# Staging and splitting of down-projection operands: loads separated from splits, batched in threes, and queued behind PSUM evictions

A Trainium2 kernel in Tile, reviewed for correctness before it was run.

## The reference

~~~python
import math
import jax, jax.numpy as jnp
from jax import lax
import numpy as np
D_MODEL = 1024
BATCH = 1
SEQ = 1024
DEPTH = 2
N_META = 16
N_MIXERS = 2
N_A_LAYERS = (DEPTH + 1) // 2
N_B_LAYERS = DEPTH // 2
SC_WIDTH = 3
D_RNN = 1280
RG_BLOCKS = 10
RG_BLOCK_DIM = D_RNN // RG_BLOCKS
RG_CONV_WIDTH = 4
RG_C = 8.0
D_FF = 2816
FFN_CONV_WIDTH = 3
RMS_EPS = 1e-6
kernel_name = "hybrid_shortconv_rglru_convffn"
def rms_norm(x, g):
    xf = x.astype(jnp.float32)
    var = jnp.mean(xf * xf, axis=-1, keepdims=True)
    return (xf * lax.rsqrt(var + RMS_EPS) * g.astype(jnp.float32)).astype(x.dtype)
def causal_dwconv(x, w):
    k_width = w.shape[0]
    t_len = x.shape[1]
    xp = jnp.pad(x, ((0, 0), (k_width - 1, 0), (0, 0)))
    y = xp[:, 0:t_len] * w[0]
    for k in range(1, k_width):
        y = y + xp[:, k:k + t_len] * w[k]
    return y
def short_conv_mixer(x, w_in, conv_w, w_out):
    h = jnp.einsum('btd,de->bte', x, w_in)
    b_gate, c_gate, v = jnp.split(h, 3, axis=-1)
    u = causal_dwconv(c_gate * v, conv_w)
    return jnp.einsum('btd,de->bte', b_gate * u, w_out)
def _lin_rec_combine(left, right):
    a_l, b_l = left
    a_r, b_r = right
    return a_l * a_r, a_r * b_l + b_r
def rglru_block(x, w_in, conv_w, conv_b, w_gate_a, b_gate_a, w_gate_x, b_gate_x, lam, w_out):
    bsz, t_len, _ = x.shape
    h = jnp.einsum('btd,de->bte', x, w_in)
    g_branch, r_branch = jnp.split(h, 2, axis=-1)
    gate = jax.nn.gelu(g_branch, approximate=True)
    u = causal_dwconv(r_branch, conv_w) + conv_b
    ub = u.reshape(bsz, t_len, RG_BLOCKS, RG_BLOCK_DIM)
    r = jax.nn.sigmoid(jnp.einsum('btki,kij->btkj', ub, w_gate_a).reshape(bsz, t_len, D_RNN) + b_gate_a)
    i = jax.nn.sigmoid(jnp.einsum('btki,kij->btkj', ub, w_gate_x).reshape(bsz, t_len, D_RNN) + b_gate_x)
    log_a = -RG_C * r.astype(jnp.float32) * jax.nn.softplus(-lam.astype(jnp.float32))
    a = jnp.exp(log_a)
    mult = jnp.sqrt(-jnp.expm1(2.0 * log_a))
    b = mult * (i * u).astype(jnp.float32)
    _, hs = lax.associative_scan(_lin_rec_combine, (a, b), axis=1)
    y = hs.astype(x.dtype) * gate
    return jnp.einsum('bte,ed->btd', y, w_out)
def conv_gated_mlp(x, w_up, conv_w, w_down):
    h = jnp.einsum('btd,df->btf', x, w_up)
    h = causal_dwconv(h, conv_w)
    g, v = jnp.split(h, 2, axis=-1)
    return jnp.einsum('btf,fd->btd', jax.nn.silu(g) * v, w_down)
def setup_inputs(seed: int = 0) -> dict:
    key = jax.random.key(seed)
    ks = jax.random.split(key, 24)
    f32 = jnp.float32
    D = D_MODEL
    def nrm(k, shape, scale):
        return jax.random.normal(k, shape, f32) * scale
    x = jax.random.normal(ks[0], (BATCH, SEQ, D), f32)
    meta_tokens = nrm(ks[1], (N_META, D), 1.0)
    norm_mix_g = 1.0 + nrm(ks[2], (DEPTH, D), 0.01)
    norm_ffn_g = 1.0 + nrm(ks[3], (DEPTH, D), 0.01)
    final_norm_g = 1.0 + nrm(ks[4], (D,), 0.01)
    sc_w_in = nrm(ks[5], (N_A_LAYERS, D, 3 * D), D ** -0.5)
    sc_conv_w = nrm(ks[6], (N_A_LAYERS, SC_WIDTH, D), SC_WIDTH ** -0.5)
    sc_w_out = nrm(ks[7], (N_A_LAYERS, D, D), D ** -0.5)
    rg_w_in = nrm(ks[8], (N_B_LAYERS, D, 2 * D_RNN), D ** -0.5)
    rg_conv_w = nrm(ks[9], (N_B_LAYERS, RG_CONV_WIDTH, D_RNN), RG_CONV_WIDTH ** -0.5)
    rg_conv_b = nrm(ks[10], (N_B_LAYERS, D_RNN), 0.01)
    rg_w_gate_a = nrm(ks[11], (N_B_LAYERS, RG_BLOCKS, RG_BLOCK_DIM, RG_BLOCK_DIM), RG_BLOCK_DIM ** -0.5)
    rg_b_gate_a = nrm(ks[12], (N_B_LAYERS, D_RNN), 0.01)
    rg_w_gate_x = nrm(ks[13], (N_B_LAYERS, RG_BLOCKS, RG_BLOCK_DIM, RG_BLOCK_DIM), RG_BLOCK_DIM ** -0.5)
    rg_b_gate_x = nrm(ks[14], (N_B_LAYERS, D_RNN), 0.01)
    a_c = jax.random.uniform(ks[15], (N_B_LAYERS, D_RNN), f32, 0.9, 0.999)
    a_base = a_c ** (1.0 / RG_C)
    rg_lambda = jnp.log(a_base) - jnp.log1p(-a_base)
    rg_w_out = nrm(ks[16], (N_B_LAYERS, D_RNN, D), D_RNN ** -0.5)
    ffn_w_up = nrm(ks[17], (DEPTH, D, 2 * D_FF), D ** -0.5)
    ffn_conv_w = nrm(ks[18], (DEPTH, FFN_CONV_WIDTH, 2 * D_FF), FFN_CONV_WIDTH ** -0.5)
    ffn_w_down = nrm(ks[19], (DEPTH, D_FF, D), D_FF ** -0.5)
    return {"x": x, "meta_tokens": meta_tokens, "norm_mix_g": norm_mix_g,
            "norm_ffn_g": norm_ffn_g, "final_norm_g": final_norm_g,
            "sc_w_in": sc_w_in, "sc_conv_w": sc_conv_w, "sc_w_out": sc_w_out,
            "rg_w_in": rg_w_in, "rg_conv_w": rg_conv_w, "rg_conv_b": rg_conv_b,
            "rg_w_gate_a": rg_w_gate_a, "rg_b_gate_a": rg_b_gate_a,
            "rg_w_gate_x": rg_w_gate_x, "rg_b_gate_x": rg_b_gate_x,
            "rg_lambda": rg_lambda, "rg_w_out": rg_w_out,
            "ffn_w_up": ffn_w_up, "ffn_conv_w": ffn_conv_w, "ffn_w_down": ffn_w_down}
def reference(x, meta_tokens, norm_mix_g, norm_ffn_g, final_norm_g,
              sc_w_in, sc_conv_w, sc_w_out,
              rg_w_in, rg_conv_w, rg_conv_b, rg_w_gate_a, rg_b_gate_a,
              rg_w_gate_x, rg_b_gate_x, rg_lambda, rg_w_out,
              ffn_w_up, ffn_conv_w, ffn_w_down):
    bsz = x.shape[0]
    meta = jnp.broadcast_to(meta_tokens.astype(x.dtype)[None], (bsz, N_META, x.shape[-1]))
    h = jnp.concatenate([meta, x], axis=1)
    for layer in range(DEPTH):
        hn = rms_norm(h, norm_mix_g[layer])
        j = layer // N_MIXERS
        if layer % N_MIXERS == 0:
            mix = short_conv_mixer(hn, sc_w_in[j], sc_conv_w[j], sc_w_out[j])
        else:
            mix = rglru_block(hn, rg_w_in[j], rg_conv_w[j], rg_conv_b[j],
                              rg_w_gate_a[j], rg_b_gate_a[j], rg_w_gate_x[j], rg_b_gate_x[j],
                              rg_lambda[j], rg_w_out[j])
        h = h + mix
        h = h + conv_gated_mlp(rms_norm(h, norm_ffn_g[layer]), ffn_w_up[layer],
                               ffn_conv_w[layer], ffn_w_down[layer])
    out = rms_norm(h, final_norm_g)
    return out[:, N_META:]
_first_inputs = setup_inputs
def setup_inputs(seed=0):
    import zlib
    import numpy as np
    out = dict(_first_inputs(seed))
    spreads = {}
    factors = {}
    for name, (base, spread) in spreads.items():
        noise = np.random.default_rng([zlib.crc32(name.encode()), seed]).standard_normal(out[name].shape)
        drawn = base * np.exp(spread * noise) if base else spread * noise
        out[name] = __import__('jax').numpy.asarray(drawn.astype(out[name].dtype))
    for name, factor in factors.items():
        out[name] = (out[name] * factor).astype(out[name].dtype)
    return out
_narrow_inputs = setup_inputs
def setup_inputs(seed=0):
    out = dict(_narrow_inputs(seed))
    wider = {'norm_mix_g': 4.14,
     'norm_ffn_g': 8.22,
     'final_norm_g': 6.48,
     'rg_b_gate_a': 12.0,
     'rg_b_gate_x': 12.0}
    for name, times in wider.items():
        mean = out[name].mean()
        out[name] = (mean + times * (out[name] - mean)).astype(out[name].dtype)
    return out
_drawn_inputs = setup_inputs
def setup_inputs(seed=0):
    import zlib
    import numpy as np
    out = dict(_drawn_inputs(seed))
    spreads = {}
    factors = {'rg_b_gate_a': 7.842, 'rg_b_gate_x': 4.965}
    for name, (base, spread) in spreads.items():
        noise = np.random.default_rng([zlib.crc32(name.encode()), seed]).standard_normal(out[name].shape)
        drawn = base * np.exp(spread * noise) if base else spread * noise
        out[name] = __import__('jax').numpy.asarray(drawn.astype(out[name].dtype))
    for name, factor in factors.items():
        out[name] = (out[name] * factor).astype(out[name].dtype)
    return out
~~~

## The kernel before

This version passed the check below.

~~~python
from contextlib import ExitStack
import concourse.bass as bass
import concourse.tile as tile
from concourse import mybir
from concourse._compat import with_exitstack
FP32 = mybir.dt.float32
F32R = mybir.dt.float32r
AF = mybir.ActivationFunctionType
ALU = mybir.AluOpType
ENG = mybir.EngineType
P = 128
D = 1024
KD = D // P
N_META = 16
SEQ = 1024
T = SEQ + N_META
D_RNN = 1280
NR = D_RNN // P
D_FF = 2816
NF = D_FF // P
EPS = 1e-6
ALL = (0, 260)
TAIL = (8, 258)
OUT = (N_META, 256)
ORDER = (1, 2, 6, 5, 7, 4, 3)
NJ = KD // 2
SC_GROUPS = (8,)
RG_GROUPS = (5, 5)
FF_GROUPS = ((9, 7, 6), (9, 10, 3))
PLAIN = {("sc_w_in", 0): 2, ("ffn_w_up", 0): 1, ("rg_w_in", 0): 1, ("ffn_w_up", 1): 1}
LAST = ("ffn_w_down", 1, 2)
PIECE = 4
def sc_units():
    out = []
    for i in range(0, KD, 2):
        out += [("cv", i, KD + i, 2 * KD + i), ("cv", i + 1, KD + i + 1, 2 * KD + i + 1), ("b", i, i, i + 1)]
    return out
def rg_units():
    return [("rg", i, NR + i, i) for i in range(NR)]
def ff_units():
    return [("ff", i, i, NF + i) for i in range(NF)]
def unit_block(name, layer, m0, m1, plain):
    quads = [[(2 * j + 1, m0), (2 * j + 1, m1), (2 * j, m1), (2 * j, m0)] for j in range(NJ)]
    if plain:
        return (name, layer, [t for q in quads for t in q])
    return (name, layer, [q[i] for i in range(4) for q in quads])
def unit_order(u0, n):
    out = [(u0, 1)]
    for u in range(u0, n):
        out += [(u, p) for p in (2, 6, 5, 7)]
        if u < n - 1:
            out.append((u + 1, 1))
        out += [(u, p) for p in (4, 3)]
    return out
def down_block(name, layer, groups, g):
    k0, n = sum(groups[:g]), groups[g]
    ks = range(k0, k0 + n)
    if (name, layer, g) == LAST:
        return (name, layer, [(k, m) for m in range(KD) for k in ks])
    return (name, layer, [(k, m + i) for m in range(0, KD, 2) for k in ks for i in range(2)])
def stages():
    return [
        ("sc_w_in", 0, sc_units(), PLAIN["sc_w_in", 0], "sc_w_out", SC_GROUPS),
        ("ffn_w_up", 0, ff_units(), PLAIN["ffn_w_up", 0], "ffn_w_down", FF_GROUPS[0]),
        ("rg_w_in", 0, rg_units(), PLAIN["rg_w_in", 0], "rg_w_out", RG_GROUPS),
        ("ffn_w_up", 1, ff_units(), PLAIN["ffn_w_up", 1], "ffn_w_down", FF_GROUPS[1]),
    ]
def plan():
    out = []
    for name, layer, units, n_plain, down, groups in stages():
        out += [unit_block(name, layer, m0, m1, u < n_plain) for u, (_, _, m0, m1) in enumerate(units)]
        if name == "rg_w_in":
            out += [("gates", i, [None, None]) for i in range(NR)]
        for g in range(len(groups)):
            out.append(down_block(down, layer, groups, g))
    return out
def block_cols(b):
    return len(b[2]) * P
SMALL = {}
def _lay_out_small():
    at = 0
    for name, n in (
        ("g_mix0", KD), ("g_ffn0", KD), ("g_mix1", KD), ("g_ffn1", KD), ("g_fin", KD),
        ("sc_conv", 3 * KD), ("ff_conv0", 6 * NF), ("ff_conv1", 6 * NF), ("rg_conv", 4 * NR),
        ("rg_conv_b", NR), ("b_a", NR), ("b_x", NR), ("lam", NR),
    ):
        SMALL[name] = (at, n)
        at += n
    return at
N_SMALL = _lay_out_small()
@with_exitstack
def trunk_kernel(ctx: ExitStack, tc: tile.TileContext, xt: bass.AP, small: bass.AP, ws: bass.AP, out: bass.AP):
    nc = tc.nc
    keep = ctx.enter_context(tc.tile_pool(name="keep", bufs=1))
    wpool = ctx.enter_context(tc.tile_pool(name="wpool", bufs=2))
    xpool = ctx.enter_context(tc.tile_pool(name="xpool", bufs=28))
    rpool = ctx.enter_context(tc.tile_pool(name="rpool", bufs=9))
    dram = ctx.enter_context(tc.tile_pool(name="dram", bufs=1, space=bass.MemoryType.DRAM))
    psum = ctx.enter_context(tc.tile_pool(name="psum", bufs=4, space=bass.MemoryType.PSUM))
    ctx.enter_context(tc.manual_schedule(engines={ENG.PE}))
    def banks():
        return psum.tile([P, 2, 512], FP32, tag="ps", name="ps")
    def row(name, dtype=FP32):
        return rpool.tile([P, T], dtype, tag="row", name=name, padded_shape=[P, T + 4])
    def wide_row(name):
        return rpool.tile([P, T + 4], FP32, tag="row", name=name)
    def half(t, off, tok, s):
        a, n = tok
        return t[:, off + a:off + a + 4 * n].rearrange("p (b s n) -> p b s n", b=2, s=2)[:, :, s, :]
    def flat(t, n):
        return t[:, :2 * n].rearrange("p (b n) -> p b n", b=2)
    cv = keep.tile([P, N_SMALL], FP32, name="cv")
    nc.scalar.dma_start(cv, small)
    def col(name, i):
        at, n = SMALL[name]
        return cv[:, at + i:at + i + 1]
    ones = keep.tile([P, P], F32R, name="ones")
    nc.gpsimd.memset(ones.bitcast(FP32), 1.0 / D)
    eps = keep.tile([P, 1], FP32, name="eps")
    nc.gpsimd.memset(eps, EPS)
    rn = keep.tile([P, T], FP32, name="rn")
    sp8 = keep.tile([P, NR], FP32, name="sp8")
    nsp8 = keep.tile([P, NR], FP32, name="nsp8")
    def softplus_lam():
        with tc.tile_pool(name="lamp", bufs=1) as lp:
            at, n = SMALL["lam"]
            lam = cv[:, at:at + n]
            z = lp.tile([P, NR], FP32, name="z")
            w = lp.tile([P, NR], FP32, name="w")
            w2 = lp.tile([P, NR], FP32, name="w2")
            acc = lp.tile([P, NR], FP32, name="lacc")
            nc.vector.scalar_tensor_tensor(z, lam, -1.0, lam, op0=ALU.mult, op1=ALU.max)
            nc.scalar.activation(z, z, AF.Exp, scale=-1.0)
            nc.vector.tensor_scalar_add(w, z, 2.0)
            nc.vector.reciprocal(w, w)
            nc.vector.tensor_mul(w, w, z)
            nc.vector.tensor_mul(w2, w, w)
            nc.vector.tensor_scalar(acc, w2, 2.0 / 17.0, 2.0 / 15.0, op0=ALU.mult, op1=ALU.add)
            for d in (13.0, 11.0, 9.0, 7.0, 5.0, 3.0, 1.0):
                nc.vector.tensor_mul(acc, acc, w2)
                nc.vector.tensor_scalar_add(acc, acc, 2.0 / d)
            nc.vector.tensor_mul(acc, acc, w)
            nc.vector.tensor_scalar(w2, lam, -1.0, 0.0, op0=ALU.mult, op1=ALU.max)
            nc.vector.tensor_add(acc, acc, w2)
            nc.vector.tensor_scalar_mul(sp8, acc, 8.0)
            nc.vector.tensor_scalar_mul(nsp8, acc, -8.0)
    blocks = plan()
    offsets = [0]
    for b in blocks:
        offsets.append(offsets[-1] + P * block_cols(b))
    index = {}
    for q, b in enumerate(blocks):
        index.setdefault((b[0], b[1]), []).append(q)
    def block(q):
        return ws[offsets[q]:offsets[q + 1]].rearrange("(p n) -> p n", p=P)
    C = NJ * P
    def fetch(q, at, n):
        raw = wpool.tile([P, C], FP32, tag="wraw", name="wraw", bufs=5)
        nc.sync.dma_start(raw[:, :n], block(q)[:, at:at + n])
        return raw
    def split_weights(src, n):
        hi = wpool.tile([P, C], F32R, tag="whi", name="whi", bufs=6)
        lo = wpool.tile([P, C], F32R, tag="wlo", name="wlo", bufs=6)
        nc.scalar.copy(hi[:, :n], src)
        nc.vector.tensor_sub(lo[:, :n], src, hi[:, :n].bitcast(FP32))
        return hi, lo
    def staging(tag):
        return wpool.tile([P, T], FP32, tag=tag, name=tag, bufs=1)
    def plain_piece(q, at, n):
        state = {}
        def load():
            state["raw"] = fetch(q, at, n)
        return load, lambda: split_weights(state["raw"][:, :n], n)
    def raw_piece(q, at, n):
        state = {}
        def load():
            state["raw"] = wpool.tile([P, n], FP32, tag="wgate", name="wgate", bufs=2)
            nc.sync.dma_start(state["raw"], block(q)[:, at:at + n])
        return load, lambda: state["raw"]
    def unit_pieces(q):
        st = {}
        def load(p):
            if p == 1:
                st[11] = fetch(q, 3 * C, C)
                st["s13"] = staging("s13")
                nc.sync.dma_start(st["s13"][:, :2 * C], block(q)[:, 2 * C:4 * C])
                nc.gpsimd.dma_start(st["s13"][:, :2 * C], block(q)[:, C:3 * C], accum_op=ALU.add)
            elif p == 2:
                st[12] = fetch(q, 0, C)
            elif p == 4:
                st[22] = fetch(q, C, C)
        def make(p):
            if p == 6:
                s24 = st["s24"] = staging("s24")
                nc.vector.tensor_add(s24[:, :C], st["s13"][:, :C], st[11])
                nc.vector.tensor_add(s24[:, C:2 * C], s24[:, :C], st[12])
            src = {
                1: lambda: st[11], 2: lambda: st[12], 4: lambda: st[22],
                5: lambda: st["s13"][:, :C], 7: lambda: st["s13"][:, C:2 * C],
                6: lambda: st["s24"][:, :C], 3: lambda: st["s24"][:, C:2 * C],
            }[p]()
            return split_weights(src, C)
        return {p: (lambda p=p: load(p), lambda p=p: make(p)) for p in ORDER}
    program = []
    def step(pieces, fn):
        program.append((pieces, fn))
    def hook(fn):
        program.append((None, fn))
    def run():
        pieces = []
        for ps, _ in program:
            pieces += [p for p in ps or () if p not in pieces]
        made, state = {}, {"loaded": 0, "made": 0}
        def ahead(i, last, loads=9, makes=6):
            while state["loaded"] < min(max(i + loads, last + 1), len(pieces)):
                pieces[state["loaded"]][0]()
                state["loaded"] += 1
            while state["made"] < min(max(i + makes, last + 1), len(pieces)):
                p = pieces[state["made"]]
                made[p] = p[1]()
                state["made"] += 1
        for q, (ps, fn) in enumerate(program):
            if ps is None:
                fn()
                continue
            if ps:
                at = [pieces.index(p) for p in ps]
                ahead(min(at), max(at), *((3, 2) if min(at) < NJ - 1 else (5, 5) if min(at) < NJ else ()))
            fn(*[made[p] for p in ps])
    def square(h, m, tok, sq=None):
        a, e = tok[0], tok[0] + 4 * tok[1]
        if m == 0:
            nc.scalar.activation(rn[:, a:e], h[:, a:e], AF.Square)
            return
        sq = row("sq") if sq is None else sq
        nc.scalar.activation(sq[:, a:e], h[:, a:e], AF.Square)
        nc.vector.tensor_add(rn[:, a:e], rn[:, a:e], sq[:, a:e])
    def temp(dtype=FP32):
        return wpool.tile([P, 2 * ALL[1]], dtype, tag="tt", name="tt", bufs=3)
    def add_norm(tok, after=None):
        a0, n = tok
        for b in range(2):
            parts = {}
            a = a0 + 2 * n * b
            def first(a=a, parts=parts):
                ah, al = temp(F32R), temp(F32R)
                nc.scalar.copy(ah[:, :2 * n], rn[:, a:a + 2 * n])
                nc.vector.tensor_sub(al[:, :2 * n], rn[:, a:a + 2 * n], ah[:, :2 * n].bitcast(FP32))
                parts["x"] = ah, al
            def second(a=a, parts=parts):
                ps = banks()
                for s in range(2):
                    for q, x in enumerate(parts["x"]):
                        nc.tensor.matmul(ps[:, s, :n], lhsT=ones, rhs=x[:, s * n:(s + 1) * n], start=(q == 0), stop=(q == 1))
                r = rn[:, a:a + 2 * n]
                nc.scalar.activation(r.rearrange("p (s n) -> p s n", s=2), ps[:, :, :n], AF.Sqrt, bias=eps)
                nc.vector.reciprocal(r, r)
                if after is not None:
                    after(a, a + 2 * n)
            hook(first)
            step((), second)
    X = {}
    def split_x(src, n):
        t = xpool.tile([P, 4 * ALL[1]], F32R, tag="x", name="x")
        hi, lo = t[:, :2 * n], t[:, 2 * ALL[1]:2 * ALL[1] + 2 * n]
        nc.scalar.copy(flat(hi, n), src)
        nc.vector.tensor_sub(flat(lo, n), src, flat(hi, n).bitcast(FP32))
        return hi, lo
    def quarters(h0, h1, tok):
        return [half(h, 0, tok, s) for h in (h0, h1) for s in range(2)]
    def plain_operands(j, h0, h1, tok, gain):
        n = tok[1]
        for i, (p, b) in enumerate(zip((1, "12", 2, 3), quarters(h0, h1, tok))):
            g = col(gain, 2 * j + i // 2)
            t = xpool.tile([P, 4 * ALL[1]], F32R, tag="x", name="x")
            hi, lo = X[p, j] = t[:, :2 * n], t[:, 2 * ALL[1]:2 * ALL[1] + 2 * n]
            nc.scalar.activation(flat(hi, n), b, AF.Copy, scale=g)
            nc.vector.scalar_tensor_tensor(flat(lo, n), b, g, flat(hi, n).bitcast(FP32), op0=ALU.mult, op1=ALU.subtract)
    def apply_gain(j, h0, h1, tok, gain):
        a, e = tok[0], tok[0] + 4 * tok[1]
        for m, h in ((2 * j, h0), (2 * j + 1, h1)):
            nc.scalar.activation(h[:, a:e], h[:, a:e], AF.Copy, scale=col(gain, m))
    def sum_operands(j, h0, h1, tok):
        n = tok[1]
        b11, b12, b21, b22 = quarters(h0, h1, tok)
        t1, t2 = flat(temp(), n), flat(temp(), n)
        nc.vector.tensor_sub(t1, b11, b12)
        nc.vector.scalar_tensor_tensor(t2, t1, -1.0, b22, op0=ALU.mult, op1=ALU.subtract)
        X[6, j] = split_x(t2, n)
        X[5, j] = split_x(t1, n)
        t3 = flat(temp(), n)
        nc.vector.tensor_sub(t3, b22, b12)
        X[7, j] = split_x(t3, n)
        t4 = flat(temp(), n)
        nc.vector.scalar_tensor_tensor(t4, t2, -1.0, b21, op0=ALU.mult, op1=ALU.subtract)
        X[4, j] = split_x(t4, n)
    def up(name, layer, units, tok, n_plain, new_out, finish, between=lambda u: None, in_last=(), n_late=0, before_pair=lambda j: None, after_plain=lambda js: None):
        a, n = tok
        bank, outs = {}, {}
        qs = index[name, layer]
        def plain_unit(u, j, w):
            for m, b in ((0, 0), (0, 1), (1, 0), (1, 1)):
                if j == 0:
                    bank[u, m, b] = banks()
                ps = bank[u, m, b]
                t = slice(b * n, (b + 1) * n)
                for s in range(2):
                    k = 0
                    for odd in range(2):
                        c = ((3, 0), (2, 1))[m][odd]
                        hi, lo = (x[:, c * P:(c + 1) * P] for x in w)
                        xh, xl = X[((1, "12"), (2, 3))[odd][s], j]
                        for wt, x in ((hi, xh), (hi, xl), (lo, xh)):
                            nc.tensor.matmul(
                                ps[:, s, :n], lhsT=wt, rhs=x[:, t],
                                start=(j == 0 and k == 0), stop=(j == NJ - 1 and k == 5),
                            )
                            k += 1
                if j == NJ - 1:
                    with tc.high_priority():
                        if u not in outs:
                            outs[u] = [new_out(u, 0), new_out(u, 1)]
                        to, off = outs[u][m]
                        to = to[:, off + a + 2 * b * n:off + a + 2 * (b + 1) * n].rearrange("p (s n) -> p s n", s=2)
                        nc.scalar.activation(to, ps[:, :, :n], AF.Copy, scale=(1.0, -1.0)[m])
                        del bank[u, m, b]
        def product(u, p, w):
            which = {1: "a", 6: "a", 7: "a", 4: "a", 2: "b", 5: "c", 3: "c"}[p]
            first, last = p in (1, 2, 5), p in (4, 2, 3)
            if first:
                bank[u, which] = banks()
            ps = bank[u, which]
            hi, lo = w
            for j in range(NJ):
                c = slice(j * P, (j + 1) * P)
                xh, xl = X[p, j]
                for b in range(2):
                    t = slice(b * n, (b + 1) * n)
                    for r, (wt, x) in enumerate(((hi, xh), (hi, xl), (lo, xh))):
                        nc.tensor.matmul(
                            ps[:, b, :n], lhsT=wt[:, c], rhs=x[:, t],
                            start=(first and j == 0 and r == 0), stop=(last and j == NJ - 1 and r == 2),
                            skip_group_check=True,
                        )
            with tc.high_priority():
                take(u, p)
        def take(u, p):
            def quarter(m, s):
                t, off = outs[u][m]
                return half(t, off, tok, s)
            ga, gb, gc = (bank[u, k][:, :, :n] if (u, k) in bank else None for k in "abc")
            if p == 1:
                outs[u] = [new_out(u, 0)]
                nc.scalar.copy(quarter(0, 0), ga)
            elif p == 2:
                nc.vector.tensor_add(quarter(0, 0), gb, quarter(0, 0))
            elif p == 6:
                nc.scalar.copy(quarter(0, 1), ga)
            elif p == 7:
                outs[u].append(new_out(u, 1))
                nc.scalar.copy(quarter(1, 1), ga)
                nc.vector.tensor_add(quarter(1, 1), gc, quarter(1, 1))
            elif p == 4:
                nc.scalar.copy(quarter(1, 0), ga)
            elif p == 3:
                nc.vector.tensor_add(quarter(0, 1), gc, quarter(0, 1))
        def finish_unit(u):
            for k in "abc":
                bank.pop((u, k), None)
            finish(u, *(t for t, _ in outs.pop(u)))
        for u in range(n_plain):
            for j in range(NJ):
                if u == 0:
                    hook(lambda j=j: before_pair(j))
                step((plain_piece(qs[u], j * C, C),), lambda w, u=u, j=j: plain_unit(u, j, w))
                if u == 0 and j == NJ - 1:
                    hook(lambda: after_plain(range(2)))
                if u == n_plain - 1 and j == NJ // 2 - 1 and u:
                    hook(lambda: after_plain(range(2, NJ)))
        pieces = {u: unit_pieces(qs[u]) for u in range(n_plain, len(units))}
        calls = list(in_last)
        spots = (2, 6, 5, 7, 4, 3)[-len(calls):]
        for u, p in unit_order(n_plain, len(units)):
            step((pieces[u][p],), lambda w, u=u, p=p: product(u, p, w))
            if u == len(units) - 1 and p in spots and len(calls) > n_late:
                hook(calls.pop(0))
            if (u, p) == (n_plain, 6):
                yield
                for v in range(n_plain):
                    between(v)
                    hook(lambda v=v: finish_unit(v))
            if p == 3:
                between(u)
                hook(lambda u=u: finish_unit(u))
        for c in calls:
            hook(c)
    def down(name, layer, groups, zd, tok, residual, ready, at=lambda g, m: None):
        a, n = tok
        e = a + 4 * n
        z, h = {}, {}
        starts = [sum(groups[:g]) for g in range(len(groups) + 1)]
        def bring(k):
            which = k % 3
            s = row("zs") if which == 2 else staging(("s13", "s24")[which])
            nc.gpsimd.dma_start(s[:, a:e], zd[k][:, a:e])
            hi = xpool.tile([P, 4 * ALL[1]], F32R, tag="x", name="zh")
            lo = xpool.tile([P, 4 * ALL[1]], F32R, tag="x", name="zl")
            nc.scalar.copy(hi[:, a:e], s[:, a:e])
            nc.vector.tensor_sub(lo[:, a:e], s[:, a:e], hi[:, a:e].bitcast(FP32))
            z[k] = hi, lo
        def bring_some(ks):
            return lambda: [bring(k) for k in ks]
        def products(ps, w, g, c):
            t = slice(a + c * n, a + (c + 1) * n)
            for i, (hi, lo, at_) in enumerate(w):
                zh, zl = z[starts[g] + i]
                k = slice(at_ * P, (at_ + 1) * P)
                for r, (wt, x) in enumerate(((hi, zh), (hi, zl), (lo, zh))):
                    nc.tensor.matmul(ps, lhsT=wt[:, k], rhs=x[:, t], start=(i == 0 and r == 0), stop=(i == len(w) - 1 and r == 2))
        ps_of = {}
        def pair(g, m, c, w):
            k1 = groups[g]
            for i in range(c, min(c + 2, k1)):
                zh, zl = z[starts[g] + i]
                for r in range(2):
                    k = slice((2 * (i - c) + r) * P, (2 * (i - c) + r + 1) * P)
                    for b in range(2):
                        if i == 0:
                            ps_of[r, b] = banks()
                        if i == k1 - 1 and g == b == 0:
                            h[m + r] = row("h")
                        ps = ps_of[r, b]
                        for s in range(2):
                            t = slice(a + (2 * b + s) * n, a + (2 * b + s + 1) * n)
                            for q, (wt, x) in enumerate(((0, zh), (0, zl), (1, zh))):
                                nc.tensor.matmul(
                                    ps[:, s, :n], lhsT=w[wt][:, k], rhs=x[:, t],
                                    start=(i == 0 and q == 0), stop=(i == k1 - 1 and q == 2),
                                )
                        if i == k1 - 1:
                            t = h[m + r][:, a + 2 * b * n:a + 2 * (b + 1) * n].rearrange("p (s n) -> p s n", s=2)
                            with tc.high_priority():
                                if g:
                                    nc.vector.tensor_add(t, ps[:, :, :n], t)
                                else:
                                    nc.vector.tensor_copy(t, ps[:, :, :n])
                    if i == k1 - 1 and g == 0:
                        nc.gpsimd.dma_start(h[m + r][:, a:e], residual(m + r)[:, a:e], accum_op=ALU.add)
                    if i == k1 - 1 and g == len(groups) - 1:
                        ready(m + r, h)
        def last_in_chunks(g, *parts):
            k = groups[g]
            w = [(hi, lo, c) for hi, lo in parts for c in range(PIECE)]
            root = give = None
            for c in range(4):
                t = slice(a + c * n, a + (c + 1) * n)
                for m in range(KD):
                    if m == 4 and c:
                        root()
                        if c < 3:
                            give()
                    ps = banks()
                    products(ps[:, 0, :n], w[m * k:(m + 1) * k], g, c)
                    with tc.high_priority():
                        nc.vector.tensor_add(h[m][:, t], ps[:, 0, :n], h[m][:, t])
                    if c == 3 and m == KD - 1:
                        last_give = give
                    root, give = ready(m, h, c, t) or (root, give)
            root()
            last_give()
            give()
        def steps():
            for g, k in enumerate(groups):
                q = index[name, layer][g]
                if (name, layer, g) == LAST:
                    step(tuple(plain_piece(q, c * C, C) for c in range(k * KD // PIECE)), lambda *w, g=g: last_in_chunks(g, *w))
                    break
                new = list(range(starts[g + 1], starts[g + 2])) if g + 1 < len(groups) else []
                spare = new[:14 - k]
                new = new[14 - k:]
                for m in range(0, KD, 2):
                    for c in range(0, k, 2):
                        w = min(2, k - c) * 2 * P
                        step((plain_piece(q, (m * k + 2 * c) * P, w),), lambda w, g=g, m=m, c=c: pair(g, m, c, w))
                        if m > 0 and spare:
                            hook(bring_some([spare.pop(0)]))
                        if m == KD - 2:
                            hook(bring_some(new[:2]))
                            new = new[2:]
                    if m == KD - 2:
                        hook(bring_some(new))
                    at(g, m)
        first = list(range(groups[0]))
        return steps, [bring_some(first[i:i + 2]) for i in range(0, len(first), 2)]
    def conv(t, cin, off, wname, at, taps, a, e):
        for k in range(taps - 2, -1, -1):
            s = off - (taps - 1) + k
            nc.vector.scalar_tensor_tensor(
                t[:, a:e], cin[:, a + s:e + s], col(wname, at + k), t[:, a:e], op0=ALU.mult, op1=ALU.add
            )
    def spilled(name, n):
        return [dram.tile([P, T], FP32, name=f"{name}{i}") for i in range(n)]
    def next_operands(hd, tok, gain):
        a, e = tok[0], tok[0] + 4 * tok[1]
        def ready(m, h):
            nc.sync.dma_start(hd[m][:, a:e], h[m][:, a:e])
            j = m // 2
            pair = (j, h[m - 1], h[m], tok) if m % 2 else None
            if m == KD - 1:
                plain_operands(*pair, gain)
            square(h[m], m, tok)
            if m % 2 and m < KD - 1:
                plain_operands(*pair, gain)
            if m in (1, 3):
                apply_gain(*pair, gain)
                sum_operands(*pair)
            if m == KD - 1:
                for j in (NJ - 2, NJ - 1):
                    pair = j, h[2 * j], h[2 * j + 1], tok
                    apply_gain(*pair, gain)
                    sum_operands(*pair)
        return ready
    rn2 = {}
    h0 = {}
    def first_operands(j):
        for m in range(2 * j, 2 * j + 2):
            h0[m] = row("h")
            nc.sync.dma_start(h0[m], xt[:, m, :])
        plain_operands(j, h0[2 * j], h0[2 * j + 1], ALL, "g_mix0")
    def first_rest(js):
        if 0 in js:
            for m in range(KD):
                square(h0[m], m, ALL, staging(("s13", "s24")[m % 2]))
        for j in js:
            pair = j, h0[2 * j], h0[2 * j + 1], ALL
            apply_gain(*pair, "g_mix0")
            sum_operands(*pair)
    def sc_out(u, m):
        if sc_units()[u][0] == "b" or m == 0:
            return row("c"), 0
        t = wide_row("cin")
        nc.gpsimd.memset(t[:, :2], 0.0)
        return t, 2
    zd0 = spilled("zsc", KD)
    us = {}
    def sc_finish(u, t0, t1):
        kind, i = sc_units()[u][:2]
        if kind == "cv":
            c, cin = t0, t1[:, 2:T + 2]
            nc.vector.scalar_tensor_tensor(cin, c, -1.0, cin, op0=ALU.mult, op1=ALU.mult)
            nc.vector.tensor_mul(cin, cin, rn2[0])
            nc.scalar.activation(c, cin, AF.Copy, scale=col("sc_conv", 3 * i + 2))
            conv(c, t1, 2, "sc_conv", 3 * i, 3, 0, T)
            nc.vector.tensor_mul(c, c, rn)
            us[i] = c
            return
        for k, (t, sign) in enumerate(((t0, 1.0), (t1, -1.0))):
            nc.vector.scalar_tensor_tensor(t, t, sign, us.pop(i + k), op0=ALU.mult, op1=ALU.mult)
            nc.sync.dma_start(zd0[i + k], t)
    def square_rn(a, e):
        if not rn2:
            rn2[0] = row("rn2")
        nc.vector.tensor_mul(rn2[0][:, a:e], rn[:, a:e], rn[:, a:e])
    hd = [spilled(f"h{i}_", KD) for i in range(3)]
    def mixer_then(up_args, norm, down_args, extra=None, at=None):
        steps, brings = down(*down_args, **({"at": at} if at else {}))
        gen = up(*up_args, **dict(extra or {}, in_last=brings))
        next(gen)
        add_norm(*norm)
        for _ in gen:
            pass
        steps()
    mixer_then(
        ("sc_w_in", 0, sc_units(), ALL, 2, sc_out, sc_finish), (ALL, square_rn),
        ("sc_w_out", 0, SC_GROUPS, zd0, ALL, lambda m: xt[:, m, :], next_operands(hd[0], ALL, "g_ffn0")),
        extra={"before_pair": first_operands, "after_plain": first_rest, "n_late": 1},
    )
    def ffn(layer, tok, otok, src, ready):
        zd = spilled(f"zff{layer}_", NF)
        wconv = f"ff_conv{layer}"
        a, e = tok[0], T
        oa = otok[0]
        def new_out(u, m):
            t = wide_row("cin")
            if a == 0:
                nc.gpsimd.memset(t[:, :2], 0.0)
            return t, 2
        def finish(u, g, v):
            ts = []
            for part, (cin, sign) in enumerate(((g, 1.0), (v, -1.0))):
                c = cin[:, a + 2:e + 2]
                nc.vector.scalar_tensor_tensor(c, c, sign, rn[:, a:e], op0=ALU.mult, op1=ALU.mult)
                at = 3 * (part * NF + u)
                t = row("t")
                nc.scalar.activation(t[:, oa:], cin[:, oa + 2:e + 2], AF.Copy, scale=col(wconv, at + 2))
                conv(t, cin, 2, wconv, at, 3, oa, e)
                if part == 0:
                    nc.scalar.activation(t[:, oa:], t[:, oa:], AF.Silu)
                ts.append(t)
            tg, tv = ts
            nc.vector.tensor_mul(tv[:, oa:], tv[:, oa:], tg[:, oa:])
            nc.sync.dma_start(zd[u][:, oa:], tv[:, oa:])
        mixer_then(
            ("ffn_w_up", layer, ff_units(), tok, 1, new_out, finish), (tok,),
            ("ffn_w_down", layer, FF_GROUPS[layer], zd, otok, lambda m: src[m], ready),
        )
    hook(softplus_lam)
    ffn(0, ALL, ALL, hd[0], next_operands(hd[1], ALL, "g_mix1"))
    zd1 = spilled("zrg", NR)
    rg = {}
    gate_pieces = [raw_piece(q, 0, 2 * P) for layer in range(NR) for q in index["gates", layer]]
    def rg_out(u, m):
        if m:
            return row("g"), 0
        t = wide_row("cin")
        nc.gpsimd.memset(t[:, :3], 0.0)
        return t, 3
    def rg_finish(i, cin, g):
        r = cin[:, 3:T + 3]
        nc.vector.tensor_mul(r, r, rn)
        u = row("u")
        nc.scalar.activation(u, r, AF.Identity, scale=col("rg_conv", 4 * i + 3), bias=col("rg_conv_b", i))
        conv(u, cin, 3, "rg_conv", 4 * i, 4, 0, T)
        nc.vector.scalar_tensor_tensor(g, g, -1.0, rn, op0=ALU.mult, op1=ALU.mult)
        rg[i] = u, g
    def gates(i, w):
        u, g = rg.pop(i)
        n = ALL[1]
        ra, ix, th = row("ra"), row("ix"), row("th")
        for q, (bias, got) in enumerate((("b_a", ra), ("b_x", ix))):
            c = slice(q * P, (q + 1) * P)
            for b in range(2):
                ps = banks()
                for s in range(2):
                    t = slice((2 * b + s) * n, (2 * b + s + 1) * n)
                    nc.tensor.matmul(ps[:, s, :n], lhsT=w[:, c], rhs=u[:, t], start=True, stop=True)
                t = got[:, 2 * b * n:2 * (b + 1) * n].rearrange("p (s n) -> p s n", s=2)
                with tc.high_priority():
                    nc.scalar.activation(t, ps[:, :, :n], AF.Sigmoid, bias=col(bias, i))
        nc.gpsimd.tensor_mul(ix, ix, u)
        nc.scalar.activation(th, ra, AF.Tanh, scale=sp8[:, i:i + 1])
        nc.scalar.activation(ra, ra, AF.Exp, scale=nsp8[:, i:i + 1])
        nc.scalar.activation(u, ra, AF.Square)
        nc.vector.scalar_tensor_tensor(th, u, 1.0, th, op0=ALU.add, op1=ALU.mult)
        nc.scalar.activation(th, th, AF.Sqrt)
        a = TAIL[0]
        nc.scalar.activation(g[:, a:], g[:, a:], AF.Gelu_apprx_tanh)
        nc.vector.tensor_mul(ix, ix, th)
        nc.vector.tensor_tensor_scan(th, ra, ix, 0.0, op0=ALU.mult, op1=ALU.add)
        nc.vector.tensor_mul(g[:, a:], th[:, a:], g[:, a:])
        nc.sync.dma_start(zd1[i][:, a:], g[:, a:])
    def add_gates(i):
        step((gate_pieces[i],), lambda w: gates(i, w))
    mixer_then(
        ("rg_w_in", 0, rg_units(), ALL, 1, rg_out, rg_finish), (ALL,),
        ("rg_w_out", 0, RG_GROUPS, zd1, TAIL, lambda m: hd[1][m], next_operands(hd[2], TAIL, "g_ffn1")),
        extra={"between": lambda u: add_gates(u - 1) if u else None},
        at=lambda g, m: add_gates(NR - 1) if (g, m) == (0, 0) else None,
    )
    def give_out(m, h, t, c):
        last = c == 3
        nc.vector.scalar_tensor_tensor(h[m][:, t], h[m][:, t], col("g_fin", m), rn[:, t], op0=ALU.mult, op1=ALU.mult)
        queue = (nc.sync, nc.scalar)[m % 2] if last else nc.sync
        queue.dma_start(out[:, m, t.start - N_META:t.stop - N_META], h[m][:, t])
    late = []
    def last_ready(m, h, c, t):
        n = t.stop - t.start
        if m == 0:
            nc.scalar.activation(rn[:, t], h[m][:, t], AF.Square)
        else:
            sq = wpool.tile([P, 2 * ALL[1]], FP32, tag="tt", name="sq", bufs=3)
            nc.scalar.activation(sq[:, :n], h[m][:, t], AF.Square)
            if c == 3 and m >= KD - 2:
                late.append(sq)
            else:
                (nc.vector if c == 3 else nc.gpsimd).tensor_add(rn[:, t], rn[:, t], sq[:, :n])
        if m < KD - 1:
            return None
        def root():
            ps = banks()
            parts = [rn[:, t]] + [sq[:, :n] for sq in late]
            for i, x in enumerate(parts):
                nc.tensor.matmul(ps[:, 0, :n], lhsT=ones.bitcast(FP32), rhs=x, start=(i == 0), stop=(i == len(parts) - 1))
            nc.scalar.activation(rn[:, t], ps[:, 0, :n], AF.Sqrt, bias=eps)
            nc.vector.reciprocal(rn[:, t], rn[:, t])
        def give():
            for m in range(KD):
                give_out(m, h, t, c)
        return root, give
    ffn(1, TAIL, OUT, hd[2], last_ready)
    run()
def _by_channel(v):
    import numpy as _np
    v = _np.asarray(v)
    rows = v.reshape(-1, v.shape[-1] // P, P)
    return rows.transpose(2, 1, 0).reshape(P, -1)
def _block(inputs, b):
    import numpy as _np
    if b[0] == "gates":
        both = [inputs["rg_w_gate_a"][0, b[1]], inputs["rg_w_gate_x"][0, b[1]]]
        return _np.concatenate(both, axis=1)
    name, layer, tiles = b
    w = inputs[name][layer]
    return _np.concatenate([w[k * P:(k + 1) * P, m * P:(m + 1) * P] for k, m in tiles], axis=1)
def kernel(**inputs):
    import numpy as _np
    import concourse.bacc as _bacc
    from concourse.bass_utils import run_bass_kernel_spmd as _run
    inputs = {k: _np.asarray(v) for k, v in inputs.items()}
    tokens = _np.concatenate([inputs["meta_tokens"], inputs["x"][0]], axis=0)
    xt = _np.ascontiguousarray(tokens.T.reshape(KD, P, T).transpose(1, 0, 2))
    parts = {
        "g_mix0": inputs["norm_mix_g"][0], "g_ffn0": inputs["norm_ffn_g"][0],
        "g_mix1": inputs["norm_mix_g"][1], "g_ffn1": inputs["norm_ffn_g"][1],
        "g_fin": inputs["final_norm_g"], "sc_conv": inputs["sc_conv_w"][0],
        "ff_conv0": inputs["ffn_conv_w"][0], "ff_conv1": inputs["ffn_conv_w"][1],
        "rg_conv": inputs["rg_conv_w"][0], "rg_conv_b": inputs["rg_conv_b"][0],
        "b_a": inputs["rg_b_gate_a"][0], "b_x": inputs["rg_b_gate_x"][0], "lam": inputs["rg_lambda"][0],
    }
    small = _np.ascontiguousarray(_np.concatenate([_by_channel(parts[n]) for n in SMALL], axis=1))
    ws = _np.concatenate([_block(inputs, b).reshape(-1) for b in plan()])
    arrays = {"in_xt": xt, "in_small": small, "in_ws": ws}
    nc = _bacc.Bacc("TRN2", target_bir_lowering=False, num_devices=1)
    args = [nc.dram_tensor(n, a.shape, mybir.dt.from_np(a.dtype), kind="ExternalInput").ap() for n, a in arrays.items()]
    args.append(nc.dram_tensor("out_0", (P, KD, SEQ), FP32, kind="ExternalOutput").ap())
    with tile.TileContext(nc) as tc:
        trunk_kernel(tc, *args)
    r = _run(nc, [arrays], core_ids=[0])
    got = r.results[0]["out_0"]
    return _np.ascontiguousarray(got.transpose(2, 1, 0).reshape(1, SEQ, D))
~~~

## The change

The change separates bringing a down-projection operand back from DRAM into two parts: a DMA into a staging buffer, and a later hi/lo split on the scalar and vector engines. Each call now splits the operands that the previous call loaded and then starts the next loads, three at a time for the first group, so that DMA latency is hidden behind the matmuls of the last up-projection unit. The splits are queued with `tc.issue_after` behind the most recent PSUM evictions, so that they do not delay the copies that free banks for the tensor engine.

~~~diff
--- before.py
+++ after.py
@@ -258,8 +258,9 @@
                 if after is not None:
                     after(a, a + 2 * n)
             hook(first)
             step((), second)
+    evictions = {}
     X = {}
     def split_x(src, n):
         t = xpool.tile([P, 4 * ALL[1]], F32R, tag="x", name="x")
         hi, lo = t[:, :2 * n], t[:, 2 * ALL[1]:2 * ALL[1] + 2 * n]
@@ -350,21 +351,21 @@
                 return half(t, off, tok, s)
             ga, gb, gc = (bank[u, k][:, :, :n] if (u, k) in bank else None for k in "abc")
             if p == 1:
                 outs[u] = [new_out(u, 0)]
-                nc.scalar.copy(quarter(0, 0), ga)
+                evictions["scalar"] = nc.scalar.copy(quarter(0, 0), ga)
             elif p == 2:
-                nc.vector.tensor_add(quarter(0, 0), gb, quarter(0, 0))
+                evictions["vector"] = nc.vector.tensor_add(quarter(0, 0), gb, quarter(0, 0))
             elif p == 6:
-                nc.scalar.copy(quarter(0, 1), ga)
+                evictions["scalar"] = nc.scalar.copy(quarter(0, 1), ga)
             elif p == 7:
                 outs[u].append(new_out(u, 1))
-                nc.scalar.copy(quarter(1, 1), ga)
-                nc.vector.tensor_add(quarter(1, 1), gc, quarter(1, 1))
+                evictions["scalar"] = nc.scalar.copy(quarter(1, 1), ga)
+                evictions["vector"] = nc.vector.tensor_add(quarter(1, 1), gc, quarter(1, 1))
             elif p == 4:
-                nc.scalar.copy(quarter(1, 0), ga)
+                evictions["scalar"] = nc.scalar.copy(quarter(1, 0), ga)
             elif p == 3:
-                nc.vector.tensor_add(quarter(0, 1), gc, quarter(0, 1))
+                evictions["vector"] = nc.vector.tensor_add(quarter(0, 1), gc, quarter(0, 1))
         def finish_unit(u):
             for k in "abc":
                 bank.pop((u, k), None)
             finish(u, *(t for t, _ in outs.pop(u)))
@@ -378,9 +379,9 @@
                 if u == n_plain - 1 and j == NJ // 2 - 1 and u:
                     hook(lambda: after_plain(range(2, NJ)))
         pieces = {u: unit_pieces(qs[u]) for u in range(n_plain, len(units))}
         calls = list(in_last)
-        spots = (2, 6, 5, 7, 4, 3)[-len(calls):]
+        spots = {4: (2, 5, 4, 3), 3: (5, 4, 3)}[len(calls)]
         for u, p in unit_order(n_plain, len(units)):
             step((pieces[u][p],), lambda w, u=u, p=p: product(u, p, w))
             if u == len(units) - 1 and p in spots and len(calls) > n_late:
                 hook(calls.pop(0))
@@ -398,26 +399,37 @@
         a, n = tok
         e = a + 4 * n
         z, h = {}, {}
         starts = [sum(groups[:g]) for g in range(len(groups) + 1)]
-        def bring(k):
+        def fetch_operand(k):
             which = k % 3
-            s = row("zs") if which == 2 else staging(("s13", "s24")[which])
+            s = raw_z[k] = row("zs") if which == 2 else staging(("s13", "s24")[which])
             nc.gpsimd.dma_start(s[:, a:e], zd[k][:, a:e])
+        def split_operand(k):
+            s = raw_z.pop(k)
             hi = xpool.tile([P, 4 * ALL[1]], F32R, tag="x", name="zh")
             lo = xpool.tile([P, 4 * ALL[1]], F32R, tag="x", name="zl")
             nc.scalar.copy(hi[:, a:e], s[:, a:e])
             nc.vector.tensor_sub(lo[:, a:e], s[:, a:e], hi[:, a:e].bitcast(FP32))
             z[k] = hi, lo
-        def bring_some(ks):
-            return lambda: [bring(k) for k in ks]
+        def bring_some(load, split=()):
+            def call():
+                with ExitStack() as order:
+                    for i in evictions.values():
+                        order.enter_context(tc.issue_after(i.ins))
+                    for k in split:
+                        split_operand(k)
+                for k in load:
+                    fetch_operand(k)
+            return call
         def products(ps, w, g, c):
             t = slice(a + c * n, a + (c + 1) * n)
             for i, (hi, lo, at_) in enumerate(w):
                 zh, zl = z[starts[g] + i]
                 k = slice(at_ * P, (at_ + 1) * P)
                 for r, (wt, x) in enumerate(((hi, zh), (hi, zl), (lo, zh))):
                     nc.tensor.matmul(ps, lhsT=wt[:, k], rhs=x[:, t], start=(i == 0 and r == 0), stop=(i == len(w) - 1 and r == 2))
+        raw_z = {}
         ps_of = {}
         def pair(g, m, c, w):
             k1 = groups[g]
             for i in range(c, min(c + 2, k1)):
@@ -440,11 +452,12 @@
                         if i == k1 - 1:
                             t = h[m + r][:, a + 2 * b * n:a + 2 * (b + 1) * n].rearrange("p (s n) -> p s n", s=2)
                             with tc.high_priority():
                                 if g:
-                                    nc.vector.tensor_add(t, ps[:, :, :n], t)
+                                    i_ = nc.vector.tensor_add(t, ps[:, :, :n], t)
                                 else:
-                                    nc.vector.tensor_copy(t, ps[:, :, :n])
+                                    i_ = nc.vector.tensor_copy(t, ps[:, :, :n])
+                                evictions["vector"] = i_
                     if i == k1 - 1 and g == 0:
                         nc.gpsimd.dma_start(h[m + r][:, a:e], residual(m + r)[:, a:e], accum_op=ALU.add)
                     if i == k1 - 1 and g == len(groups) - 1:
                         ready(m + r, h)
@@ -475,24 +488,29 @@
                 if (name, layer, g) == LAST:
                     step(tuple(plain_piece(q, c * C, C) for c in range(k * KD // PIECE)), lambda *w, g=g: last_in_chunks(g, *w))
                     break
                 new = list(range(starts[g + 1], starts[g + 2])) if g + 1 < len(groups) else []
-                spare = new[:14 - k]
+                spare, loaded = new[:14 - k], []
                 new = new[14 - k:]
                 for m in range(0, KD, 2):
                     for c in range(0, k, 2):
                         w = min(2, k - c) * 2 * P
                         step((plain_piece(q, (m * k + 2 * c) * P, w),), lambda w, g=g, m=m, c=c: pair(g, m, c, w))
-                        if m > 0 and spare:
-                            hook(bring_some([spare.pop(0)]))
-                        if m == KD - 2:
-                            hook(bring_some(new[:2]))
+                        if m > 0 and (spare or loaded):
+                            now, loaded = loaded, [spare.pop(0)] if spare else []
+                            hook(bring_some(loaded, now))
+                        elif m == KD - 2:
+                            now, loaded = loaded, new[:2]
                             new = new[2:]
+                            hook(bring_some(loaded, now))
                     if m == KD - 2:
-                        hook(bring_some(new))
+                        hook(bring_some(new[:2], loaded))
+                        hook(bring_some(new[2:], new[:2]))
+                        hook(bring_some((), new[2:]))
                     at(g, m)
         first = list(range(groups[0]))
-        return steps, [bring_some(first[i:i + 2]) for i in range(0, len(first), 2)]
+        threes = [first[i:i + 3] for i in range(0, len(first), 3)]
+        return steps, [bring_some(l, s) for l, s in zip(threes + [()], [()] + threes)]
     def conv(t, cin, off, wname, at, taps, a, e):
         for k in range(taps - 2, -1, -1):
             s = off - (taps - 1) + k
             nc.vector.scalar_tensor_tensor(
~~~

## The check

The check is the build for the chip, then a run in the instruction-level simulator with its race detector on. The run must end, and the outputs must be finite and agree with the reference within bounds. The ways it can end:

A. it passes
B. a data race: two accesses to the same memory (SBUF, PSUM or DRAM) that nothing orders, a PSUM bank conflict among them
C. a semaphore race: a wait that different increments can meet, or an increment or clear that is not ordered with a wait and can change what the wait sees
D. deadlock or hang: instructions wait on each other for ever, whether the build finds the cycle, the simulator stops, or the run times out
E. NaN or inf turns up in an output or on the way
F. wrong values: finite, but they differ from the reference by more than the check allows
G. a read of memory that was never written or still holds another tile's data, or an access out of bounds
H. the build refuses the kernel: no space, an operand or instruction that the hardware rules do not allow, or a check of the builder such as low-precision accumulation
I. the chip stops the program with an error

## The review, before the run

**Least trusted: the short-conv stage's last operands and `n_late`.**

The calls for the first down group are now `zip(threes + [()], [()] + threes)`. With `SC_GROUPS = (8,)` this gives four calls:

1. load 0,1,2
2. split 0,1,2, load 3,4,5
3. split 3,4,5, load 6,7
4. split 6,7

The short-conv stage still passes `"n_late": 1`. The loop pops a call only under `p in spots and len(calls) > n_late`, with spots `(2, 5, 4, 3)`:

- Last unit, p=2: 4 > 1, call 1.
- p=5: 3 > 1, call 2.
- p=4: 2 > 1, call 3, which runs `fetch_operand(6)` and `fetch_operand(7)`.
- p=3: 1 > 1 is false. `hook(lambda u=u: finish_unit(u))` is then appended, and call 4 follows after the loop.

The writer of those operands is `nc.sync.dma_start(zd0[i + k], t)` in `sc_finish`, for units of kind "b". The last entry of `sc_units()` is `("b", 6, 6, 7)`, so `zd0[6]` and `zd0[7]` are written only in that unit's `finish_unit`. That hook comes after p=3.

The read `nc.gpsimd.dma_start(s[:, a:e], zd[k][:, a:e])` for k = 6 and 7 is therefore emitted before any write of those two DRAM tiles. Tile derives dependencies from emission order, so it can order only the later write after the read. It cannot make this read wait for its producer.

In the old code the late call held both the load and the split of 6,7. Holding back one call was then enough. Now only the split is held back.

The tiles in `spilled("zsc", KD)` have one name each and no earlier write. The DMA reads memory that was never written. If the build lets it through, the simulator's NaN reaches `zh`/`zl`, then every `h[m]`, and then the output, unless the early read itself is reported first.

**Other stages' first groups: safe.**
- FFN: nine operands, four calls. Units 0..8 were finished long before unit 21.
- RG-LRU: five operands, three calls, spots `(5, 4, 3)`. Gates 0..7 are emitted before the last unit's spots, and operands 0..4 are read.

**Staging reuse: safe.** At the last unit's p=2, `ahead` has made six pieces, i..i+5, which runs through p=3. All reads of the unit's `s13` and `s24` are emitted before the first fetch reuses them. Three consecutive k values use `s13`, `s24` and one row. Each call emits its splits before its new loads.

**`xpool` (28): safe.** After the plain units, 28 X tiles remain. By p=5, products 1, 2, 6 and 5 have released 16, and the first split needs 6. FFN group 0 holds 18 + 10 = 28. Splits of 14,15 come after c=2, when z0 and z1 have released four tiles. In layer 1, 16,17 are split after c=6 and 18 after c=8.

**Rows (9): safe.** At m=6 in layer 1 the peak is h0..h5, one `zs`, h6 and h7, which is nine. The `zs` rows are split without waiting on a later row.

**RG second group: safe.** `add_gates(NR - 1)` runs at (0, 0). Operands 5..9 load from m=2 on, and operand 9 loads at m=4.

**Every loaded operand is split: safe.** The `spare`/`loaded` sequence ends with nothing left over. For 18 the split comes from `bring_some(new[:2], loaded)`.

**`issue_after` edges: no cycle found.** Each points to an eviction already emitted on the same engine, and that eviction's matmuls precede the split in PE order. `raw_z` is a closure variable set before any hook runs.

**Numerics and PSUM:** bank use and matmul flags are unchanged.

The letter depends on how the early read is reported: as an unwritten read or as a NaN.

A 4%, B 3%, C 1%, D 11%, E 19%, F 2%, G 53%, H 6%, I 1%

Forecast: G

## The result

The version produced NaN or inf.

~~~text
NonfiniteError: zsc6_89 has 133120 nan elements, 100%
~~~

## The repair

A later version passed the same check. Against the failing version:

~~~diff
--- before.py
+++ after.py
@@ -591,7 +591,7 @@
     mixer_then(
         ("sc_w_in", 0, sc_units(), ALL, 2, sc_out, sc_finish), (ALL, square_rn),
         ("sc_w_out", 0, SC_GROUPS, zd0, ALL, lambda m: xt[:, m, :], next_operands(hd[0], ALL, "g_ffn0")),
-        extra={"before_pair": first_operands, "after_plain": first_rest, "n_late": 1},
+        extra={"before_pair": first_operands, "after_plain": first_rest, "n_late": 2},
     )
     def ffn(layer, tok, otok, src, ready):
         zd = spilled(f"zff{layer}_", NF)
~~~

## Why

**The fault.** The short-conv stage reads two DRAM tiles, `zd0[6]` and `zd0[7]`, before anything has written them. Three lines combine to cause it:

- the new grouping, `threes = [first[i:i + 3] for i in range(0, len(first), 3)]`;
- the pairing of a split with the next load, `bring_some(l, s) for l, s in zip(threes + [()], [()] + threes)`;
- the unchanged argument `"n_late": 1`.

**Before the change.** `SC_GROUPS = (8,)` gave four calls, for operands 0,1; 2,3; 4,5; and 6,7. Each call both loaded and split its operands. The guard `len(calls) > n_late` kept one call back until after the loop. That call was the whole of 6,7, so one was the right number.

**After the change.** There are still four calls, but they hold different work:

1. load 0,1,2
2. split 0,1,2 and load 3,4,5
3. split 3,4,5 and load 6,7
4. split 6,7

With spots `(2, 5, 4, 3)` and `n_late` of 1, calls 1 to 3 go out at p=2, p=5 and p=4 of the last unit. At p=3 the test is 1 > 1, so only call 4 is held back.

The writer is `nc.sync.dma_start(zd0[i + k], t)` in `sc_finish`. The last unit is `("b", 6, 6, 7)`. Its `finish_unit` hook is appended after the p=3 step, so the stores to tiles 6 and 7 come after the loads in the code. Dependencies follow the order in which the code issues instructions. The load therefore has no producer to wait for.

**The message.** `zsc6` is the tile named by `spilled("zsc", KD)` for index 6, which call 3 loads first. The tile has 128 × 1040 = 133120 elements. The load `zd[k][:, a:e]` with `ALL = (0, 260)` covers columns 0 to 1040, which is all of it. The simulator fills unwritten memory with NaN, so the count is 133120 and the share 100%.

**The repair.** `"n_late": 2` is the only changed line, and it cures the fault. At p=2 the test is 4 > 2 and at p=5 it is 3 > 2, so calls 1 and 2 go out there. At p=4 it is 2 > 2, which is false. Calls 3 and 4 are then appended after the loop, behind the `finish_unit` hook, so the load of 6,7 follows its store. Operands 0 to 5 need no delay: their units, 2, 5 and 8, are finished before the last unit's spots.

The cost in code order is that the split of 3,4,5 also moves past the last unit. What that does to run time is not run.

The `evictions` dictionary, the `issue_after` edges and the later-group loads stayed as they were, and the repaired version passed. They are not part of the fault. The FFN and RG-LRU stages use the default `n_late=0`. Their first groups read operands 0 to 8 and 0 to 4, whose stores are emitted before the last unit's spots.

**Not settled.** The message gives no instruction. That the load of tile 6 raised it follows from the name, the count and the repair.

## On a chip

Yes, by the code: the load of tiles 6 and 7 would still be issued ahead of their stores, so two of the eight operands of `sc_w_out` would hold whatever the DRAM held before. Unless those bytes happened to be the right ones, the output would be wrong, and nothing shown here would report it. Nothing shown says which bytes those would be, so NaN itself belongs to the simulator's fill.

## The review in hindsight

The review named the cause exactly. Two steps decided it: counting the four calls against `len(calls) > n_late` ("p=4: 2 > 1, call 3, which runs `fetch_operand(6)` and `fetch_operand(7)`") and placing the `finish_unit` hook after p=3. It also saw why the old value had worked: "Now only the split is held back."

The letter was wrong: it forecast G at 53% and gave E 19%. The review itself wrote "If the build lets it through, the simulator's NaN reaches `zh`/`zl`", but then put most weight on a report of an unwritten read. The simulator marks never-written memory by filling it with NaN, so a DMA whose source is a fresh FP32 DRAM tile shows up as nonfinite data. The refusal of bytes that still belong to an earlier tile did not occur here: the message reports NaN elements. The build accepted the early read.

## What to carry to other kernels

When a step that loads and uses data is cut into a pipelined load and a later use, recheck every constant that counts steps. Here a hold-back of one call protected the load before the cut and only the split after it. For each DRAM spill, find the line that emits its last store and the line that emits its first load, and confirm that the store comes first in code order, most of all for the last operands of a stage. In this run the DMA from a never-written DRAM tile showed as a tile that is 100% NaN. A count equal to the tile's size fits a wholly unwritten source, though NaN that had been written would give the same count.
